# A change to a kernel

A Trainium2 kernel in Tile for eight cores. Each change is traced through the code before it is run; then its result is given, and at the end why.

## The inputs

From the reference program:

~~~python
D_MODEL = 1024
BATCH = 1
SEQ = 512
DEPTH = 2
HEAD_DIM = 64
N_HEADS = D_MODEL // HEAD_DIM
A_KV_HEADS = 4
CMP_BLOCK = 32
CMP_STRIDE = 16
CMP_HIDDEN = 256
SEL_BLOCK = 64
N_SELECT = 16
WINDOW_A = 512
QUERY_BLOCK = 128
B_KV_HEADS = 2
WINDOW_B = 128
N_A_LAYERS = max(1, DEPTH // 2)
D_FF = 2816
CONV_WIDTH = 3
ROPE_THETA = 10000.0
EPS = 1e-6
NEG = -1e30
FORCE = 1e6
A_SPLIT = [N_HEADS * HEAD_DIM] + [A_KV_HEADS * HEAD_DIM] * 6 + [3 * N_HEADS]
A_IN_COLS = sum(A_SPLIT)
kernel_name = 'hybrid_nsa_swa_sink_yoco_convffn'
_drawn_inputs = setup_float32
def setup_float32(seed: int = 0) -> dict:
    key = jax.random.key(0)
    ks = jax.random.split(key, 18)
    d = D_MODEL
    n_a = N_A_LAYERS
    n_b = DEPTH - N_A_LAYERS
    f32 = jnp.float32
    def w(k, shape, fan_in):
        return jax.random.normal(k, shape, f32) * (fan_in ** -0.5)
    def gain(k, shape):
        return 1.0 + 0.02 * jax.random.normal(k, shape, f32)
    return {
        'x': jax.random.normal(ks[0], (BATCH, SEQ, d), f32),
        'norm_attn': gain(ks[1], (DEPTH, d)),
        'norm_ffn': gain(ks[2], (DEPTH, d)),
        'a_w_in': w(ks[3], (n_a, d, A_IN_COLS), d),
        'a_cmp_pos': 0.1 * jax.random.normal(ks[4], (n_a, 2, CMP_BLOCK, HEAD_DIM), f32),
        'a_cmp_w1': w(ks[5], (n_a, 2, CMP_BLOCK * HEAD_DIM, CMP_HIDDEN), CMP_BLOCK * HEAD_DIM),
        'a_cmp_w2': w(ks[6], (n_a, 2, CMP_HIDDEN, HEAD_DIM), CMP_HIDDEN),
        'a_w_out': w(ks[7], (n_a, d, d), d),
        'kv_norm': gain(ks[8], (d,)),
        'b_w_kv': w(ks[9], (d, 2 * B_KV_HEADS * HEAD_DIM), d),
        'b_w_q': w(ks[10], (n_b, d, d), d),
        'b_sinks': jax.random.normal(ks[11], (n_b, N_HEADS), f32),
        'b_w_out': w(ks[12], (n_b, d, d), d),
        'ffn_w_in': w(ks[13], (DEPTH, d, 2 * D_FF), d),
        'ffn_conv_w': w(ks[14], (DEPTH, CONV_WIDTH, 2 * D_FF), CONV_WIDTH),
        'ffn_conv_b': 0.02 * jax.random.normal(ks[15], (DEPTH, 2 * D_FF), f32),
        'ffn_w_out': w(ks[16], (DEPTH, D_FF, d), D_FF),
        'final_norm': gain(ks[17], (d,)),
    }
def setup_float32(seed=0):
    import zlib
    import numpy as np
    out = dict(_drawn_inputs(seed))
    spreads = {}
    factors = {'norm_attn': 7.632,
     'norm_ffn': 2.674,
     'kv_norm': 8.0,
     'b_sinks': 31.344,
     'ffn_conv_b': 2.68,
     'final_norm': 8.248}
    for name, (base, spread) in spreads.items():
        noise = np.random.default_rng([zlib.crc32(name.encode()), seed]).standard_normal(out[name].shape)
        drawn = base * np.exp(spread * noise) if base else spread * noise
        out[name] = jnp.asarray(drawn.astype(out[name].dtype))
    for name, factor in factors.items():
        out[name] = (out[name] * factor).astype(out[name].dtype)
    return out
def setup_inputs():
    return {k: jnp.asarray(v).astype(jnp.bfloat16) for k, v in setup_float32(0).items()}
~~~

## The kernel

This version passes the check below.

~~~python
from contextlib import ExitStack
import numpy as np
import ml_dtypes
import concourse.bass as bass
from concourse import mybir
dt = mybir.dt
ALU = mybir.AluOpType
AF = mybir.ActivationFunctionType
AX = mybir.AxisListType
BF, F16, F32 = dt.bfloat16, dt.float16, dt.float32
P = 128
T = 4
NCH = 2
CT = T // NCH
TK = CT * 16
CW = CT * 128
G8 = [list(range(8))]
NEG = -1e30
EPS = 1e-6
RS = 64.0 / 9.0
MT = [(0, 128), (128, 128), (256, 96)]
def input_shard_spec():
    return {}
def _tables():
    half = 32
    inv = np.float32(10000.0) ** (-np.arange(half, dtype=np.float32) / np.float32(half))
    ang = np.arange(512, dtype=np.float32)[:, None] * inv[None, :]
    cos = np.cos(ang).astype(np.float32).reshape(4, 128, 32).transpose(1, 0, 2)
    sin = np.sin(ang).astype(np.float32).reshape(4, 128, 32).transpose(1, 0, 2)
    sins = np.concatenate([-sin, sin], axis=2)
    cang = (np.arange(32, dtype=np.float32) * 16 + 31)[:, None] * inv[None, :]
    ccos = np.zeros((128, 32), np.float32)
    csin = np.zeros((128, 64), np.float32)
    ccos[:32] = 0.5 * np.cos(cang)
    csin[:32, :32] = -0.5 * np.sin(cang)
    csin[:32, 32:] = 0.5 * np.sin(cang)
    row = (np.arange(128) >= 31).astype(np.float32)[:, None]
    ident = np.eye(128, dtype=np.float32)
    c32 = np.concatenate(
        [cos.reshape(128, 128), sins.reshape(128, 256), ccos, csin, row, ident], axis=1
    )
    q = np.arange(128)[:, None]
    k = np.arange(128)[None, :]
    prev = np.where(k > q, 0.0, NEG)
    cur = np.where(k <= q, 0.0, NEG)
    cm = np.zeros((128, 4, 32))
    for t in range(4):
        e = np.arange(32)[None, :] * 16 + 31
        cm[:, t, :] = np.where(e <= t * 128 + q, 0.0, NEG)
    bfm = np.concatenate([ident, prev, cur, cm.reshape(128, 128)], axis=1).astype(ml_dtypes.bfloat16)
    sel = (np.arange(128)[:, None] % 16 == np.arange(16)[None, :]).astype(np.float16)
    f16m = np.concatenate([ident.astype(np.float16), sel], axis=1)
    c16 = np.concatenate([bfm, f16m.view(ml_dtypes.bfloat16)], axis=1)
    return np.ascontiguousarray(c32), np.ascontiguousarray(c16)
def kernel(tc, ins, outs):
    nc = tc.nc
    V, S, PE, PO, SY = nc.vector, nc.scalar, nc.tensor, nc.gpsimd, nc.sync
    dbg = ins.get("_dbg", {})
    pid = SY.partition_id()
    grp = pid // 2
    grpB = pid // 4
    c32, c16 = _tables()
    c32d = nc.inline_tensor(c32, name="c32")
    c16d = nc.inline_tensor(c16, name="c16")
    with tc.sbuf_pool(name="w", bufs=1) as wp, tc.sbuf_pool(name="a", bufs=1) as ap_, \
            tc.sbuf_pool(name="r", bufs=3) as rp, \
            tc.psum_pool(name="mm", bufs=3) as pmm, tc.psum_pool(name="ps", bufs=3) as pss, \
            tc.psum_pool(name="po", bufs=1) as poo, ExitStack() as es_:
        early = ExitStack()
        ep = early.enter_context(tc.sbuf_pool(name="e", bufs=1))
        def etile(shape, d, name):
            return ep.tile(shape, d, name=name)
        def wt(shape, d, name):
            return wp.tile(shape, d, name=name)
        def mm(shape, d=F32, name="mm"):
            return pmm.tile(shape, d, name="mmt", tag="mm")
        def ds(a, n):
            return bass.ds(a, n)
        xs = [etile([P, 1024], BF, f"x{t}") for t in range(T)]
        x2 = ins["x"][0]
        wA = etile([P, 8, 518], BF, "wA")
        wv3 = ins["a_w_in"][0].rearrange("(k p) c -> p k c", p=P)
        k16 = wt([P, c16.shape[1]], BF, "k16")
        gn = wt([48, P], BF, "gn")
        def ld_wa(i):
            base = [1536, 2048, 1024, 1280, 1792, 2304][i]
            SY.dma_start(out=wA[:, :, 128 + 64 * i:192 + 64 * i], in_=wv3[:, :, ds(grp * 64 + base, 64)])
        wmt = wt([P, 512], BF, "wmt")
        V.memset(wmt[:], 0.0)
        pob = [poo.tile([P, 512], F32, name=f"pob{i}") for i in range(2)]
        def warm(n, rhs=None):
            for i in range(n):
                r_ = wmt[:, 0:128] if rhs is None else rhs
                PE.matmul(pob[0][:, 384:384 + r_.shape[-1]], wmt[:, 0:128], r_, start=True, stop=True)
        S.dma_start(out=gn[0:16, :], in_=ins["norm_attn"][:, :].rearrange("l (k p) -> (l k) p", p=P))
        S.dma_start(out=k16[:], in_=c16d[:, :])
        S.dma_start(out=xs[0][:], in_=x2[0:P, :])
        SY.dma_start(out=wA[:, :, 0:128], in_=wv3[:, :, ds(pid * 128, 128)])
        ld_wa(0)
        ld_wa(1)
        for t in (1, 2, 3):
            SY.dma_start(out=xs[t][:], in_=x2[t * P:(t + 1) * P, :])
        k32 = wt([P, c32.shape[1]], F32, "k32")
        SY.dma_start(out=k32[:], in_=c32d[:, :])
        for i in range(2, 6):
            ld_wa(i)
        SY.dma_start(out=wA[:, :, 512:518], in_=wv3[:, :, ds(pid * 6 + 2560, 6)])
        SY.dma_start(out=gn[16:32, :], in_=ins["norm_ffn"][:, :].rearrange("l (k p) -> (l k) p", p=P))
        SY.dma_start(out=gn[32:40, :], in_=ins["kv_norm"][:].rearrange("(k p) -> k p", p=P))
        SY.dma_start(out=gn[40:48, :], in_=ins["final_norm"][:].rearrange("(k p) -> k p", p=P))
        w1 = etile([P, 32, 256], BF, "w1")
        for a in range(2):
            SY.dma_start(out=w1[64 * a:64 * a + 64, :, :],
                         in_=ins["a_cmp_w1"][0, a].rearrange("(i d) h -> d i h", d=64))
        posn = wt([32, 2, 64], BF, "posn")
        SY.dma_start(out=posn[:], in_=ins["a_cmp_pos"][0].rearrange("a i d -> i a d"))
        w2 = wt([P, 2, 2, 64], BF, "w2")
        for a in range(2):
            SY.dma_start(out=w2[:, a, :, :], in_=ins["a_cmp_w2"][0, a].rearrange("(h p) d -> p h d", p=P))
        xo = [wt([TK, 1024], BF, f"xo{c}") for c in range(NCH)]
        for t in range(T):
            SY.dma_start(out=xo[t // CT][16 * (t % CT):16 * (t % CT) + 16, :], in_=x2[ds(pid * 16 + t * P, 16), :])
        wo = [wt([P, 8, 1024], BF, "wo0"), None]
        SY.dma_start(out=wo[0][:], in_=ins["a_w_out"][0].rearrange("(k p) c -> p k c", p=P))
        fin = [wt([P, 8, 704], BF, "fin0"), None]
        fout = [wt([P, 3, 1024], BF, "fout0"), None]
        cvn = wt([8, 704], BF, "cvn")
        def load_ffn(l):
            v = ins["ffn_w_in"][l].rearrange("(k p) c -> p k c", p=P)
            for s in range(2):
                SY.dma_start(out=fin[l][:, :, 352 * s:352 * s + 352], in_=v[:, :, ds(pid * 352 + 2816 * s, 352)])
            o = ins["ffn_w_out"][l]
            SY.dma_start(out=fout[l][:, 0:2, :], in_=o[ds(pid * 352, 256), :].rearrange("(k p) c -> p k c", p=P))
            SY.dma_start(out=fout[l][0:96, 2, :], in_=o[ds(pid * 352 + 256, 96), :])
        for l in range(2):
            for s in range(2):
                SY.dma_start(out=cvn[4 * l:4 * l + 3, 352 * s:352 * s + 352],
                             in_=ins["ffn_conv_w"][l][:, ds(pid * 352 + 2816 * s, 352)])
                SY.dma_start(out=cvn[4 * l + 3:4 * l + 4, 352 * s:352 * s + 352],
                             in_=ins["ffn_conv_b"][l:l + 1, ds(pid * 352 + 2816 * s, 352)])
        load_ffn(0)
        wB = wt([P, 8, 256], BF, "wB")
        SY.dma_start(out=wB[:, :, 0:128], in_=ins["b_w_q"][0].rearrange("(k p) c -> p k c", p=P)[:, :, ds(pid * 128, 128)])
        bkv = ins["b_w_kv"][:, :].rearrange("(k p) c -> p k c", p=P)
        for s in range(2):
            SY.dma_start(out=wB[:, :, 128 + 64 * s:192 + 64 * s], in_=bkv[:, :, ds(grpB * 64 + 128 * s, 64)])
        snk = wt([P, 2], BF, "snk")
        SY.dma_start(out=snk[:], in_=ins["b_sinks"][0, ds(pid * 2, 2)].partition_broadcast(P))
        identb = k16[:, 0:128]
        mprev = k16[:, 128:256]
        mcur = k16[:, 256:384]
        mband = k16[:, 128:384]
        def cmask(t):
            return k16[:, 384 + 32 * t:384 + 32 * t + 31]
        ident16 = k16[:, 512:640].bitcast(F16)
        sel = k16[:, 640:656].bitcast(F16)
        cos = k32[:, 0:128].rearrange("p (t d) -> p t d", t=4)
        sins = k32[:, 128:384].rearrange("p (t d) -> p t d", t=4)
        ccos = k32[:, 384:416]
        csin = k32[:, 416:480]
        rowv = k32[:, 480:481]
        identf = k32[:, 481:609]
        ones = wt([P, P], BF, "ones")
        V.memset(ones[:], 1.0 / 1024.0)
        gT = wt([P, 48], F32, "gT")
        def begin():
            pw = mm([P, 512])
            for i in range(8):
                PE.matmul(pw[:], wmt[:, 0:128], wmt[:], start=True, stop=True)
            pg = mm([P, 48], BF)
            PE.transpose(pg[:, 0:16], gn[0:16, :], identb[0:16, 0:16])
            S.copy(gT[:, 0:16], pg[:, 0:16])
            for k in range(8):
                S.mul(whi[:, k, :], wA[:, k, 0:256], gT[:, k:k + 1])
        cv = wt([P, 6, 8], F32, "cv")
        def gains():
            pg = mm([P, 48], BF)
            PE.transpose(pg[:], gn[:], identb[0:48, 0:48])
            S.copy(gT[:, 16:48], pg[:, 16:48])
        def conv_params():
            pc = mm([P, 6, 8], BF)
            for s in range(2):
                for m, (o, n) in enumerate(MT):
                    PE.transpose(pc[0:n, 3 * s + m, :], cvn[0:8, 352 * s + o:352 * s + o + n], identb[0:8, 0:8])
            S.copy(cv[:, 0:2, :], pc[:, 0:2, :])
            S.copy(cv[0:96, 2, :], pc[0:96, 2, :])
            S.mul(cv[:, 3:5, :], pc[:, 3:5, :], 0.5)
            S.mul(cv[0:96, 5, :], pc[0:96, 5, :], 0.5)
        def g_ap(i, w):
            return gT[:, 8 * i:8 * i + 8].unsqueeze(2).to_broadcast([P, 8, w])
        def rsqrt(out, x, n, more=False):
            y = rp.tile([P, n], F32, name="rsy", tag=f"rsy{n}", bufs=2)
            a = rp.tile([P, n], F32, name="rsa", tag=f"rsa{n}", bufs=2)
            V.tensor_scalar(out=y[:].bitcast(dt.int32), in0=x.bitcast(dt.int32), scalar1=-0.5, scalar2=1597463007.0,
                            op0=ALU.mult, op1=ALU.add)
            V.tensor_tensor(out=a[:], in0=y[:], in1=y[:], op=ALU.mult)
            V.tensor_tensor(out=a[:], in0=a[:], in1=x, op=ALU.mult)
            V.scalar_tensor_tensor(out=a[:], in0=a[:], scalar=-10.0 / 3.0, in1=a[:], op0=ALU.add, op1=ALU.mult)
            V.scalar_tensor_tensor(out=y[:] if more else out, in0=a[:], scalar=5.0, in1=y[:], op0=ALU.add, op1=ALU.mult)
            if more:
                V.tensor_tensor(out=a[:], in0=y[:], in1=y[:], op=ALU.mult)
                V.scalar_tensor_tensor(out=a[:], in0=a[:], scalar=-0.5 / RS, in1=x, op0=ALU.mult, op1=ALU.mult)
                V.scalar_tensor_tensor(out=out, in0=a[:], scalar=1.5, in1=y[:], op0=ALU.add, op1=ALU.mult)
        xT = [etile([P, 8, P], BF, f"xT{t}") for t in range(T)]
        ssq = wt([P, T], F32, "ssq")
        rstd = wt([P, T], F32, "rstd")
        hrstd = wt([P, T], F32, "hrstd")
        msq = wt([P, T], F32, "msq")
        whi = etile([P, 8, 256], F16, "whi")
        wlo = etile([P, 8, 256], F16, "wlo")
        wvv = etile([P, 8, 262], F16, "wvv")
        def x_t(t):
            pt = mm([P, 8, P], BF)
            for k in range(8):
                PE.transpose(pt[:, k, :], xs[t][:, k * P:(k + 1) * P], identb)
            V.tensor_copy(xT[t][:], pt[:])
        def gram(t):
            pgm = mm([P, P])
            for k in range(8):
                PE.matmul(pgm[:], xT[t][:, k, :], xT[t][:, k, :], start=k == 0, stop=k == 7)
            jk = rp.tile([P, P], F16, name="jk", tag="jk", bufs=1)
            V.scalar_tensor_tensor(out=jk[:], in0=pgm[:], scalar=1.0 / 1024.0, in1=identb, op0=ALU.mult, op1=ALU.mult,
                                   accum_out=ssq[:, t:t + 1])
        def rst(t):
            sl = slice(t, t + 2)
            V.tensor_scalar(out=msq[:, sl], in0=ssq[:, sl], scalar1=EPS, scalar2=RS, op0=ALU.add, op1=ALU.mult)
            rsqrt(rstd[:, sl], msq[:, sl], 2, more=True)
            V.tensor_scalar(out=hrstd[:, sl], in0=rstd[:, sl], scalar1=0.5, scalar2=None, op0=ALU.mult)
        def mk_wlo():
            for k in range(8):
                V.scalar_tensor_tensor(out=wlo[:, k, :], in0=wA[:, k, 0:256], scalar=gT[:, k:k + 1], in1=whi[:, k, :],
                                       op0=ALU.mult, op1=ALU.subtract)
        def scale_v():
            for k in range(8):
                S.mul(wvv[:, k, :], wA[:, k, 256:518], gT[:, k:k + 1])
        cosr = etile([P, T, 32], F32, "cosr")
        sinr = etile([P, T, 64], F32, "sinr")
        qA = [wt([P, 2, P], F16, f"qA{t}") for t in range(T)]
        kT = wt([P, 4, 512], F16, "kT")
        vsb = [wt([P, 256], F16, f"vsb{t}") for t in range(T)]
        gates = [wt([P, 6], F32, f"gates{t}") for t in range(T)]
        kv = wt([P, 544], F16, "kv")
        pas = [None] * T
        def proj_qk(ts, ks=range(8)):
            for t in ts:
                if ks[0] == 0:
                    pas[t] = pss.tile([P, 4, 2, 32], F32, name="pas", tag="s") if t < 3 else mm([P, 4, 2, 32])
            for k in ks:
                for w in (whi, wlo):
                    for t in ts:
                        PE.matmul(pas[t][:], xT[t][:, k, :], w[:, k, :], start=k == 0 and w is whi, stop=k == 7 and w is wlo)
        QK = {}
        def rope_a(t):
            PO.tensor_scalar(out=cosr[:, t, :], in0=cos[:, t, :], scalar1=rstd[:, t:t + 1], scalar2=None, op0=ALU.mult)
            PO.tensor_scalar(out=sinr[:, t, :], in0=sins[:, t, :], scalar1=rstd[:, t:t + 1], scalar2=None, op0=ALU.mult)
            pa = pas[t]
            t1 = rp.tile([P, 4, 2, 32], F32, name="t1", tag="t1", bufs=2)
            t2 = rp.tile([P, 4, 2, 32], F32, name="t2", tag="t2", bufs=2)
            cb = cosr[:, t, :].unsqueeze(1).unsqueeze(1).to_broadcast([P, 4, 2, 32])
            V.tensor_tensor(out=t1[:], in0=pa[:], in1=cb, op=ALU.mult)
            for hf in range(2):
                V.tensor_tensor(out=t2[:, :, hf, :], in0=pa[:, :, 1 - hf, :],
                                in1=sinr[:, t, 32 * hf:32 * hf + 32].unsqueeze(1).to_broadcast([P, 4, 32]), op=ALU.mult)
            sm = ep.tile([P, 4, 64], F32, name="sm", tag="sm", bufs=2)
            V.tensor_tensor(out=sm[:], in0=t1[:].rearrange("p h s d -> p h (s d)"),
                            in1=t2[:].rearrange("p h s d -> p h (s d)"), op=ALU.add)
            qk = ep.tile([P, 12, 64], F16, name="qk", tag="qk", bufs=2)
            ksb = sm[:, 2:4, :].unsqueeze(2).to_broadcast([P, 2, 2, 64])
            khi = qk[:, 4:8, :].rearrange("p (b u) d -> p b u d", u=2)
            klo = qk[:, 8:12, :].rearrange("p (b u) d -> p b u d", u=2)
            S.copy(qk[:, 0:4:2, :], sm[:, 0:2, :])
            S.copy(khi, ksb)
            PO.tensor_tensor(out=qk[:, 1:4:2, :], in0=sm[:, 0:2, :], in1=qk[:, 0:4:2, :], op=ALU.subtract)
            for u in range(2):
                PO.tensor_tensor(out=klo[:, :, u, :], in0=sm[:, 2:4, :], in1=khi[:, :, u, :], op=ALU.subtract)
            QK[t] = qk
        def rope_t(t):
            qk = QK[t]
            pq = mm([P, 6, P], F16)
            for i in range(6):
                PE.transpose(pq[:, i, :], qk[:, 2 * i:2 * i + 2, :].rearrange("p a d -> p (a d)"), ident16)
            S.mul(qA[t][:], pq[:, 0:2, :], 0.125)
            V.tensor_copy(kT[:, :, t * P:(t + 1) * P], pq[:, 2:6, :])
        def proj_v(t):
            pv = mm([P, 262])
            for k in range(8):
                PE.matmul(pv[:], xT[t][:, k, :], wvv[:, k, :], start=k == 0, stop=k == 7)
            V.tensor_scalar(out=vsb[t][:, 0:128], in0=pv[:, 0:128], scalar1=rstd[:, t:t + 1], scalar2=None, op0=ALU.mult)
            S.mul(vsb[t][:, 128:256], pv[:, 128:256], rstd[:, t:t + 1])
            th = rp.tile([P, 6], F32, name="gth", tag="gth")
            S.activation(th[:], pv[:, 256:262], AF.Tanh, scale=hrstd[:, t:t + 1])
            V.tensor_scalar(out=gates[t][:], in0=th[:], scalar1=0.5, scalar2=0.5, op0=ALU.mult, op1=ALU.add)
            if t == 0:
                V.tensor_scalar(out=gates[t][:, 0:6:3], in0=gates[t][:, 0:6:3], scalar1=rowv, scalar2=None, op0=ALU.mult)
        def pk_t(t):
            pk = mm([P, P], F16)
            PE.transpose(pk[:], vsb[t][:, 0:128], ident16)
            V.tensor_copy(kv[:, t * P:(t + 1) * P], pk[:])
        hb = wt([P, 4], F32, "hb")
        z = wt([P, 4, 31], F32, "z")
        zz = wt([P, 4, 31], F32, "zz")
        hid = wt([P, 4, 31], F16, "hid")
        vcc = wt([31, 64], F16, "vcc")
        c1 = wt([31, 2, 32], F32, "c1")
        c2 = wt([31, 2, 32], F32, "c2")
        kcd = wt([31, 64], F32, "kcd")
        kcx = wt([31, 4, 64], F16, "kcx")
        kccT = wt([P, 2, 31], F16, "kccT")
        def compress():
            ppos = mm([P, 32], BF)
            PE.transpose(ppos[:], posn[:].rearrange("i a d -> i (a d)"), identb[0:32, 0:32])
            V.tensor_copy(kv[:, 512:544], ppos[:])
            phids = [mm([P, 2, 33]) for _ in range(2)]
            for hf in range(2):
                for i in range(32):
                    for a in range(2):
                        o = 64 * a
                        PE.matmul(phids[a][:, hf, :], w1[o:o + 64, i, hf * P:hf * P + P],
                                  kv[o:o + 64, i:i + 16 * 32 + 1:16], start=i == 0, stop=i == 31)
            CM["phids"] = phids
        CM = {}
        def compress_a():
            phids = CM["phids"]
            for a in range(2):
                V.tensor_copy(hb[:, 2 * a:2 * a + 2], phids[a][:, :, 32])
                V.tensor_tensor(out=z[:, 2 * a:2 * a + 2, :], in0=phids[a][:, :, 0:31],
                                in1=hb[:, 2 * a:2 * a + 2].unsqueeze(2).to_broadcast([P, 2, 31]), op=ALU.add)
            V.tensor_tensor(out=zz[:], in0=z[:], in1=z[:], op=ALU.mult)
            V.tensor_scalar(out=zz[:], in0=zz[:], scalar1=0.044715, scalar2=1.0, op0=ALU.mult, op1=ALU.add)
            V.tensor_tensor(out=zz[:], in0=zz[:], in1=z[:], op=ALU.mult)
            S.activation(zz[:], zz[:], AF.Tanh, scale=0.7978845608028654)
            V.scalar_tensor_tensor(out=hid[:], in0=zz[:], scalar=1.0, in1=z[:], op0=ALU.add, op1=ALU.mult)
        def compress_b():
            pkc = mm([P, 2, 2, 32])
            for a in range(2):
                for hf in range(2):
                    PE.matmul(pkc[0:31, a, :, :], hid[:, 2 * a + hf, :], w2[:, a, hf, :], start=hf == 0, stop=hf == 1)
            S.mul(vcc[:], pkc[0:31, 1, :, :].rearrange("p s d -> p (s d)"), 0.5)
            V.tensor_tensor(out=c1[:], in0=pkc[0:31, 0, :, :], in1=ccos[0:31, :].unsqueeze(1).to_broadcast([31, 2, 32]), op=ALU.mult)
            for hf in range(2):
                V.tensor_tensor(out=c2[:, hf, :], in0=pkc[0:31, 0, 1 - hf, :], in1=csin[0:31, 32 * hf:32 * hf + 32], op=ALU.mult)
            V.tensor_tensor(out=kcd[:], in0=c1[:].rearrange("p s d -> p (s d)"), in1=c2[:].rearrange("p s d -> p (s d)"), op=ALU.add)
            kcb = kcd[:].unsqueeze(1).to_broadcast([31, 2, 64])
            V.tensor_copy(kcx[:, 0:2, :], kcb)
            V.tensor_tensor(out=kcx[:, 2:4, :], in0=kcb, in1=kcx[:, 0:2, :], op=ALU.subtract)
        def compress_c():
            pkt = mm([P, 2, 32], F16)
            for i in range(2):
                PE.transpose(pkt[:, i, 0:31], kcx[:, 2 * i:2 * i + 2, :].rearrange("p a d -> p (a d)"), ident16[0:31, 0:31])
            V.tensor_copy(kccT[:], pkt[:, :, 0:31])
        gB = wt([P, 8, 256], F16, "gB")
        snf = wt([P, 2], F32, "snf")
        nsnk = wt([P, 2], F32, "nsnk")
        def scale_b():
            for k in range(8):
                PO.tensor_scalar(out=gB[:, k, 0:128], in0=wB[:, k, 0:128], scalar1=gT[:, 8 + k:9 + k], scalar2=None, op0=ALU.mult)
                PO.tensor_scalar(out=gB[:, k, 128:256], in0=wB[:, k, 128:256], scalar1=gT[:, 32 + k:33 + k], scalar2=None, op0=ALU.mult)
            PO.tensor_copy(snf[:], snk[:])
            PO.tensor_scalar(out=nsnk[:], in0=snk[:], scalar1=-1.0, scalar2=None, op0=ALU.mult)
        flip = [0]
        def evac(out, in_):
            flip[0] ^= 1
            if flip[0]:
                V.tensor_copy(out, in_)
            else:
                S.copy(out, in_)
        def pv_unit(po, units, vs):
            n = len(units)
            kn = units[0][2]
            pe_ = mm([P, 512], F16)
            for i, (E, o, kn) in enumerate(units):
                PE.transpose(pe_[0:kn, i * P:i * P + P], E[:, o:o + kn], ident16)
            es = rp.tile([P, 512], F16, name="es", tag="es", bufs=3)
            evac(es[0:kn, 0:n * P], pe_[0:kn, 0:n * P])
            for i, (dst, v, st, sp) in enumerate(vs):
                PE.matmul(dst, es[0:kn, i * P:i * P + P], v, start=st, stop=sp)
        osb = [[wt([P, 8, CT, 16], F16, f"osb{l}{c}") for c in range(NCH)] for l in range(2)]
        A = {}
        def sc(t, g):
            nk = (t + 1) * P
            if t not in A:
                den = rp.tile([P, 2, 3], F32, name="den", tag="den", bufs=4)
                nm = rp.tile([P, 2, 3], F32, name="nm", tag="nm", bufs=4)
                po = pob[t % 2][:, 0:384].rearrange("p (h b d) -> p h b d", h=2, b=3)
                A[t] = (den, nm, po, {}, {})
            den, nm, po, Es, _ = A[t]
            per = max(1, 512 // nk)
            us = [(h, br) for br in (1, 2) for h in range(2)][g * per:(g + 1) * per]
            ps = pss.tile([P, 512], F32, name="psS", tag="s")
            for i, (h, br) in enumerate(us):
                pp = ps[:, i * nk:(i + 1) * nk]
                PE.matmul(pp, qA[t][:, h, :], kT[:, br - 1, 0:nk], start=True, stop=False)
                PE.matmul(pp, qA[t][:, h, :], kT[:, br + 1, 0:nk], start=False, stop=False)
                PE.matmul(ps[:, (i + 1) * nk - P:(i + 1) * nk], identb, mcur, start=False, stop=True)
            nmu = rp.tile([P, 4], F32, name="nmu", tag="nmu", bufs=6)
            V.tensor_reduce(out=nmu[:, 0:len(us)], in_=ps[:, 0:len(us) * nk].rearrange("p (u k) -> p u k", k=nk),
                            axis=AX.X, op=ALU.max, negate=True)
            for i, (h, br) in enumerate(us):
                E = rp.tile([P, 512], F16, name="E", tag="E", bufs=8)
                S.activation(E[:, 0:nk], ps[:, i * nk:(i + 1) * nk], AF.Exp, bias=nmu[:, i:i + 1], accum_out=den[:, h, br:br + 1])
                Es[h, br] = E
        def et(t, u):
            den, nm, po, Es, es_ = A[t]
            h, br = u % 2, 1 + u // 2
            pe_ = mm([P, 512], F16)
            for b in range(t + 1):
                PE.transpose(pe_[:, b * P:b * P + P], Es[h, br][:, b * P:b * P + P], ident16)
            es = rp.tile([P, 512], F16, name="es", tag="es", bufs=3)
            evac(es[:, 0:(t + 1) * P], pe_[:, 0:(t + 1) * P])
            es_[u] = es
        def pv(t, u):
            den, nm, po, Es, es_ = A[t]
            h, br = u % 2, 1 + u // 2
            for b in range(t + 1):
                PE.matmul(po[:, h, br, :], es_[u][:, b * P:b * P + P], vsb[b][:, 64 * (br + 1):64 * (br + 2)], start=b == 0, stop=b == t)
        def cs(t):
            den, nm, po, Es, es_ = A[t]
            ps = pss.tile([P, 2, 31], F32, name="psC", tag="s")
            for h in range(2):
                PE.matmul(ps[:, h, :], qA[t][:, h, :], kccT[:, 0, :], start=True, stop=False)
                PE.matmul(ps[:, h, :], qA[t][:, h, :], kccT[:, 1, :], start=False, stop=False)
                PE.matmul(ps[:, h, :], identb, cmask(t), start=False, stop=True)
            V.tensor_reduce(out=nm[:, 0:2, 0], in_=ps[:], axis=AX.X, op=ALU.max, negate=True)
            E = rp.tile([P, 2, 32], F16, name="Ec", tag="Ec", bufs=4)
            for h in range(2):
                S.activation(E[:, h, 0:31], ps[:, h, :], AF.Exp, bias=nm[:, h, 0:1], accum_out=den[:, h, 0:1])
            Es["c"] = E
        def ce(t):
            den, nm, po, Es, es_ = A[t]
            pe_ = mm([P, 512], F16)
            for h in range(2):
                PE.transpose(pe_[0:31, h * P:h * P + P], Es["c"][:, h, 0:31], ident16)
            es = rp.tile([31, 256], F16, name="esc", tag="esc", bufs=2)
            evac(es[:], pe_[0:31, 0:256])
            es_["c"] = es
            r = rp.tile([P, 2, 3], F32, name="r", tag="r")
            V.reciprocal(r[:], den[:])
            V.tensor_tensor(out=r[:], in0=r[:], in1=gates[t][:].rearrange("p (h b) -> p h b", b=3), op=ALU.mult)
            es_["r"] = r
        def cp(t):
            den, nm, po, Es, es_ = A[t]
            for h in range(2):
                PE.matmul(po[:, h, 0, :], es_["c"][:, h * P:h * P + P], vcc[:, :], start=True, stop=True)
            o3 = rp.tile([P, 2, 3, 64], F32, name="o3", tag="o3", bufs=1)
            V.tensor_tensor(out=o3[:], in0=po, in1=es_["r"][:].unsqueeze(3).to_broadcast([P, 2, 3, 64]), op=ALU.mult)
            oa = rp.tile([P, 2, 64], F32, name="oa", tag="oa", bufs=2)
            V.tensor_tensor(out=oa[:], in0=o3[:, :, 0, :], in1=o3[:, :, 1, :], op=ALU.add)
            on = rp.tile([P, 2, 64], F16, name="on", tag="on", bufs=2)
            V.tensor_tensor(out=on[:], in0=oa[:], in1=o3[:, :, 2, :], op=ALU.add)
            es_["on"] = on
        def ot(t):
            o_t(0, t, A[t][4]["on"])
        def o_t(l, t, on):
            pt = mm([P, 8, 16], F16)
            PE.transpose(pt[:].rearrange("p s j -> p (s j)"), on[:].rearrange("p h d -> p (h d)"), ident16)
            S.copy(osb[l][t // CT][:, :, t % CT, :], pt[:])
        def exchange(dst, src, **kw):
            with tc.collective(replica_groups=G8, shared_outs=[dst], sems=1) as cc:
                inc = cc.remote_dma_broadcast_einops(dst, src, remote_sem=cc.sems[0], **kw)
                cc.wait_inc(cc.sems[0], inc, acquire=[dst])
        orv = [[wt([P, 8, TK], F16, f"orv{l}{c}") for c in range(NCH)] for l in range(2)]
        hsb = [wt([P, 8, TK], F32, f"hsb{c}") for c in range(NCH)]
        evy = [wt([P, 8, 8, CT, 16], F16, f"evy{c}") for c in range(NCH)]
        prv = [wt([P, CT, 1024], F16, f"prv{c}") for c in range(NCH)]
        def ex_o(l, c):
            exchange(orv[l][c][:], osb[l][c][:].rearrange("p s t j -> p s (t j)"), rearrange="R p S f -> S p R f")
        def ex_h(c, hn):
            exchange(evy[c][:].rearrange("p r k t j -> p r (k t j)"), hn[:].rearrange("p k f -> p (k f)"), repeat="R p f -> S p R f")
        NM = {}
        def norm_a(c, gi):
            hsrc = hsb[c][:]
            sq = rp.tile([P, 8, TK], BF, name="sq", tag="sq", bufs=2)
            S.activation(sq[:], hsrc, AF.Square)
            hg = hsrc
            if gi is not None:
                hgt = rp.tile([P, 8, TK], F32, name="hg", tag="hg", bufs=2)
                V.tensor_tensor(out=hgt[:], in0=hsrc, in1=g_ap(gi, TK), op=ALU.mult)
                hg = hgt[:]
            NM[c] = (sq, hg)
        def norm_b(c, odt):
            sq, hg = NM[c]
            pz = mm([P, TK])
            for k in range(8):
                PE.matmul(pz[:], ones[:], sq[:, k, :], start=k == 0, stop=k == 7)
            rs = rp.tile([P, TK], F32, name="rs", tag="rs", bufs=2)
            ms = rp.tile([P, TK], F32, name="ms", tag="ms", bufs=2)
            V.tensor_scalar(out=ms[:], in0=pz[:], scalar1=EPS, scalar2=RS, op0=ALU.add, op1=ALU.mult)
            rsqrt(rs[:], ms[:], TK)
            hn = rp.tile([P, 8, TK], odt, name="hn", tag="hn" if odt == F16 else "ho", bufs=2)
            V.tensor_tensor(out=hn[:], in0=hg, in1=rs[:].unsqueeze(1).to_broadcast([P, 8, TK]), op=ALU.mult)
            return hn
        def nb(c):
            ex_h(c, norm_b(c, F16))
        def op(l, c):
            ph = mm([P, 8, TK])
            for d in range(8):
                for r_ in range(8):
                    PE.matmul(ph[:, d, :], wo[l][:, r_, d * P:(d + 1) * P], orv[l][c][:, r_, :],
                              start=r_ == 0, stop=l == 1 and r_ == 7)
                if l == 0:
                    PE.matmul(ph[:, d, :], xo[c][:, d * P:(d + 1) * P], identb[0:TK, 0:TK], start=False, stop=True)
            if l == 0:
                S.copy(hsb[c][:], ph[:])
            else:
                V.tensor_tensor(out=hsb[c][:], in0=ph[:], in1=hsb[c][:], op=ALU.add)
            norm_a(c, 2 + l)
        u16 = [wt([P, 514], F16, f"u{m}") for m in range(6)]
        for m in range(6):
            PO.memset(u16[m][:, 0:2], 0.0)
        ACTS = {}
        def ffn_in(l, c, ms=(0, 1, 2)):
            acts = ACTS.setdefault((l, c), [])
            for m in ms:
                o, n = MT[m]
                cc = []
                for s in range(2):
                    mi = 3 * s + m
                    pu = mm([P, CT, 8, 16])
                    for k in range(8):
                        PE.matmul(pu[0:n], fin[l][:, k, 352 * s + o:352 * s + o + n],
                                  evy[c][:, :, k, :, :].rearrange("p r t j -> p t r j"), start=k == 0, stop=k == 7)
                    pf = pu[0:n].rearrange("p t r j -> p (t r j)")
                    u = u16[mi]
                    S.copy(u[0:n, 2 + c * CW:2 + (c + 1) * CW], pf)
                    def cw(i):
                        return cv[0:n, mi, 4 * l + i:4 * l + i + 1]
                    t0 = rp.tile([P, CW], F32, name="t0", tag="t0", bufs=4)
                    S.activation(t0[0:n], pf, AF.Identity, bias=cw(3), scale=cw(2))
                    V.scalar_tensor_tensor(out=t0[0:n], in0=u[0:n, 1 + c * CW:1 + (c + 1) * CW], scalar=cw(1), in1=t0[0:n],
                                           op0=ALU.mult, op1=ALU.add)
                    co = rp.tile([P, CW], F16, name="co", tag="co", bufs=3)
                    V.scalar_tensor_tensor(out=co[0:n], in0=u[0:n, c * CW:(c + 1) * CW], scalar=cw(0), in1=t0[0:n],
                                           op0=ALU.mult, op1=ALU.add)
                    cc.append(co)
                th = rp.tile([P, CW], F16, name="th", tag="th", bufs=2)
                S.activation(th[0:n], cc[0][0:n], AF.Tanh, scale=0.5)
                sg = rp.tile([P, CW], F16, name="sg", tag="sg", bufs=2)
                V.scalar_tensor_tensor(out=sg[0:n], in0=th[0:n], scalar=1.0, in1=cc[0][0:n], op0=ALU.add, op1=ALU.mult)
                act = rp.tile([P, CW], F16, name=f"act{m}", tag=f"act{m}", bufs=2)
                V.tensor_tensor(out=act[0:n], in0=sg[0:n], in1=cc[1][0:n], op=ALU.mult)
                acts.append(act)
        PT = {}
        def fo_(l, c, tts=(0, 1)):
            acts = ACTS[l, c]
            if tts[0] == 0:
                PT[l, c] = rp.tile([P, CT, 1024], F16, name="part", tag="part", bufs=2)
            part = PT[l, c]
            for tt in tts:
                for hf in range(2):
                    pp = pss.tile([P, 512], F32, name="pp", tag="s")
                    for m, (o, n) in enumerate(MT):
                        PE.matmul(pp[:], acts[m][0:n, tt * P:(tt + 1) * P], fout[l][0:n, m, hf * 512:hf * 512 + 512],
                                  start=m == 0, stop=m == 2)
                    evac(part[:, tt, hf * 512:hf * 512 + 512], pp[:])
            if tts[-1] == CT - 1:
                exchange(prv[c][:], part[:], rearrange="R (S j) t d -> S (R j) t d")
        def rd(c, gi=None):
            ph = mm([P, 8, CT, 16])
            for d in range(8):
                for tt in range(CT):
                    PE.matmul(ph[:, d, tt, :], prv[c][:, tt, d * P:(d + 1) * P], sel, start=True, stop=True)
            V.tensor_tensor(out=hsb[c][:], in0=ph[:].rearrange("p k t j -> p k (t j)"), in1=hsb[c][:], op=ALU.add)
            norm_a(c, gi)
        qTB = [wt([P, P], F16, f"qTB{t}") for t in range(T)]
        kTB = wt([P, 512], F16, "kTB")
        vB = [wt([P, 64], F16, f"vB{t}") for t in range(T)]
        QB = {}
        def pj(c):
            for tt in range(CT):
                t = c * CT + tt
                pb = mm([P, 4, 2, 32])
                ht = rp.tile([P, 8, 8, 16], F16, name="ht", tag="ht", bufs=2)
                V.tensor_copy(ht[:], evy[c][:, :, :, tt, :].rearrange("p r k j -> p k r j"))
                for k in range(8):
                    PE.matmul(pb[:], ht[:, k, :, :].rearrange("p r j -> p (r j)"), gB[:, k, :], start=k == 0, stop=k == 7)
                QB[t] = pb
            for tt in range(CT):
                t = c * CT + tt
                pb = QB[t]
                t1 = rp.tile([P, 4, 2, 32], F32, name="t1", tag="t1", bufs=2)
                t2 = rp.tile([P, 4, 2, 32], F32, name="t2", tag="t2", bufs=2)
                V.tensor_tensor(out=t1[:, 0:3], in0=pb[:, 0:3],
                                in1=cos[:, t, :].unsqueeze(1).unsqueeze(1).to_broadcast([P, 3, 2, 32]), op=ALU.mult)
                for hf in range(2):
                    V.tensor_tensor(out=t2[:, 0:3, hf, :], in0=pb[:, 0:3, 1 - hf, :],
                                    in1=sins[:, t, 32 * hf:32 * hf + 32].unsqueeze(1).to_broadcast([P, 3, 32]), op=ALU.mult)
                S.copy(vB[t][:], pb[:, 3, :, :].rearrange("p s d -> p (s d)"))
                qk = rp.tile([P, 4, 64], F16, name="qkB", tag="qkB")
                a1 = t1[:].rearrange("p h s d -> p h (s d)")
                a2 = t2[:].rearrange("p h s d -> p h (s d)")
                V.tensor_tensor(out=qk[:, 0:3, :], in0=a1[:, 0:3, :], in1=a2[:, 0:3, :], op=ALU.add)
                V.tensor_copy(qk[:, 3, :], qk[:, 2, :])
                QB[t] = qk
        def trb(c):
            for tt in range(CT):
                t = c * CT + tt
                qk = QB[t]
                pq = mm([P, 2, P], F16)
                for i in range(2):
                    PE.transpose(pq[:, i, :], qk[:, 2 * i:2 * i + 2, :].rearrange("p a d -> p (a d)"), ident16)
                S.mul(qTB[t][:], pq[:, 0, :], 0.125)
                V.tensor_copy(kTB[:, t * P:(t + 1) * P], pq[:, 1, :])
        AB = {}
        def sb(c):
            den = rp.tile([P, 4], F32, name="denB", tag="denB")
            nm = rp.tile([P, 4], F32, name="nmB", tag="nmB")
            es = rp.tile([P, 4], F32, name="esB", tag="esB")
            Es = []
            for tt in range(CT):
                t = c * CT + tt
                b0 = max(t - 1, 0)
                n = (t + 1 - b0) * P
                u = 2 * tt
                ps = [pss.tile([P, 512], F32, name="psS", tag="s") if (tt, h) != (1, 1) else mm([P, 512]) for h in range(2)]
                for h in range(2):
                    hs = slice(64 * h, 64 * h + 64)
                    PE.matmul(ps[h][:, 0:n], qTB[t][hs, :], kTB[hs, b0 * P:(t + 1) * P], start=True, stop=False)
                for h in range(2):
                    PE.matmul(ps[h][:, 0:n], identb, mband if t else mcur, start=False, stop=True)
                for h in range(2):
                    V.tensor_reduce(out=nm[:, u + h:u + h + 1], in_=ps[h][:, 0:n], axis=AX.X, op=ALU.max, negate=True)
                V.tensor_tensor(out=nm[:, u:u + 2], in0=nm[:, u:u + 2], in1=nsnk[:], op=ALU.min)
                E = rp.tile([P, 512], F16, name="E", tag="E", bufs=8)
                for h in range(2):
                    S.activation(E[:, h * n:h * n + n], ps[h][:, 0:n], AF.Exp, bias=nm[:, u + h:u + h + 1],
                                 accum_out=den[:, u + h:u + h + 1])
                V.tensor_tensor(out=es[:, u:u + 2], in0=snf[:], in1=nm[:, u:u + 2], op=ALU.add)
                Es.append(E)
            S.activation(es[:], es[:], AF.Exp)
            V.tensor_tensor(out=den[:], in0=den[:], in1=es[:], op=ALU.add)
            r = rp.tile([P, 4], F32, name="rB", tag="rB")
            V.reciprocal(r[:], den[:])
            AB[c] = (r, Es)
        def pvb(c, w=0):
            r, Es = AB[c]
            st = []
            for tt in range(CT):
                t = c * CT + tt
                nb_ = 2 if t else 1
                n = 2 * nb_
                pe_ = mm([P, 512], F16)
                for i in range(n):
                    PE.transpose(pe_[:, i * P:i * P + P], Es[tt][:, i * P:i * P + P], ident16)
                es = rp.tile([P, 512], F16, name="es", tag="es", bufs=3)
                if tt == 0:
                    V.tensor_copy(es[:, 0:n * P], pe_[:, 0:n * P])
                else:
                    S.copy(es[:, 0:n * P], pe_[:, 0:n * P])
                st.append((t, nb_, es))
            warm(w)
            ons = []
            for t, nb_, es in st:
                po = pob[t % 2][:, 0:128].rearrange("p (h d) -> p h d", h=2)
                for h in range(2):
                    for i in range(nb_):
                        b = t - nb_ + 1 + i
                        PE.matmul(po[:, h, :], es[:, (h * nb_ + i) * P:(h * nb_ + i + 1) * P], vB[b][:], start=i == 0, stop=i == nb_ - 1)
                on = rp.tile([P, 2, 64], F16, name="on", tag="on", bufs=2)
                V.tensor_tensor(out=on[:], in0=po, in1=r[:, 2 * (t % CT):2 * (t % CT) + 2].unsqueeze(2).to_broadcast([P, 2, 64]), op=ALU.mult)
                ons.append((t, on))
            warm(w)
            for t, on in ons:
                o_t(1, t, on)
            ex_o(1, c)
        FN = {}
        def fa(c):
            FN[c] = norm_b(c, BF)
        def fb(c):
            ho = FN[c]
            fn = lps["lp"].tile([16, CT, 1024], BF, name="fn", tag="fn", bufs=2)
            for tt in range(CT):
                pf = mm([16, 1024], BF)
                for d in range(8):
                    PE.transpose(pf[:, d * P:(d + 1) * P], ho[:, d, tt * 16:tt * 16 + 16], identb)
                evac(fn[:, tt, :], pf[:])
            exchange(lps["fo"][c][:], fn[:], repeat="R j t d -> S (R j) t d")
            SY.dma_start(out=outs[0][0].rearrange("(t p) d -> p t d", p=P)[:, c * CT:(c + 1) * CT, :], in_=lps["fo"][c][:])
        lps = {}
        def late():
            early.close()
            lp = es_.enter_context(tc.sbuf_pool(name="l", bufs=1, reuse_waits="tile"))
            lps["lp"] = lp
            wo[1] = lp.tile([P, 8, 1024], BF, name="wo1")
            fin[1] = lp.tile([P, 8, 704], BF, name="fin1")
            fout[1] = lp.tile([P, 3, 1024], BF, name="fout1")
            lps["fo"] = [lp.tile([P, CT, 1024], BF, name=f"fo{c}") for c in range(NCH)]
            SY.dma_start(out=wo[1][:], in_=ins["b_w_out"][0].rearrange("(k p) c -> p k c", p=P))
        def late2():
            g = orv[0][0][:, 0, 0:1]
            for d in (fin[1][:, 0, 0:1], fin[1][:, 0, 352:353], fout[1][:, 0, 0:1], fout[1][:, 2, 0:1]):
                V.tensor_copy(d, g)
            load_ffn(1)
        with tc.manual_schedule(engines={mybir.EngineType.PE}):
            begin()
            x_t(0)
            warm(10)
            x_t(1)
            mk_wlo()
            proj_qk((0, 1), range(0, 4))
            x_t(2)
            gram(0)
            gram(1)
            rst(0)
            x_t(3)
            scale_v()
            proj_qk((0, 1), range(4, 8))
            gram(2)
            gram(3)
            rst(2)
            rope_a(0)
            proj_v(0)
            proj_v(1)
            rope_a(1)
            pk_t(0)
            proj_v(2)
            rope_t(0)
            pk_t(1)
            proj_v(3)
            rope_t(1)
            pk_t(2)
            with tc.high_priority():
                pk_t(3)
            sc(0, 0)
            gains()
            compress()
            with tc.high_priority():
                compress_a()
            sc(1, 0)
            proj_qk((2,), range(0, 4))
            et(0, 0)
            et(0, 1)
            sc(1, 1)
            proj_qk((2,), range(4, 8))
            rope_a(2)
            with tc.high_priority():
                compress_b()
            pv(0, 0)
            et(0, 2)
            pv(0, 1)
            et(0, 3)
            proj_qk((3,), range(0, 4))
            pv(0, 2)
            with tc.high_priority():
                compress_c()
            et(1, 0)
            pv(0, 3)
            et(1, 1)
            proj_qk((3,), range(4, 8))
            with tc.high_priority():
                cs(0)
            with tc.high_priority():
                cs(1)
            pv(1, 0)
            et(1, 2)
            pv(1, 1)
            et(1, 3)
            with tc.high_priority():
                ce(0)
            with tc.high_priority():
                ce(1)
            pv(1, 2)
            pv(1, 3)
            rope_t(2)
            with tc.high_priority():
                cp(0)
            with tc.high_priority():
                cp(1)
            rope_a(3)
            sc(2, 0)
            sc(2, 1)
            with tc.high_priority():
                ot(0)
            with tc.high_priority():
                ot(1)
            ex_o(0, 0)
            rope_t(3)
            late()
            sc(2, 2)
            et(2, 0)
            et(2, 1)
            sc(2, 3)
            pv(2, 0)
            et(2, 2)
            late2()
            pv(2, 1)
            sc(3, 0)
            et(2, 3)
            scale_b()
            with tc.high_priority():
                op(0, 0)
            sc(3, 1)
            pv(2, 2)
            cs(2)
            cs(3)
            with tc.high_priority():
                nb(0)
            pv(2, 3)
            et(3, 0)
            sc(3, 2)
            ce(2)
            pv(3, 0)
            et(3, 1)
            cp(2)
            sc(3, 3)
            pv(3, 1)
            et(3, 2)
            ce(3)
            pv(3, 2)
            et(3, 3)
            ot(2)
            pv(3, 3)
            cp(3)
            ot(3)
            ex_o(0, 1)
            conv_params()
            ffn_in(0, 0, (0,))
            op(0, 1)
            nb(1)
            ffn_in(0, 0, (1, 2))
            ffn_in(0, 1, (0,))
            fo_(0, 0)
            ffn_in(0, 1, (1, 2))
            rd(0)
            nb(0)
            fo_(0, 1)
            warm(20)
            pj(0)
            rd(1)
            trb(0)
            warm(6)
            nb(1)
            sb(0)
            warm(16)
            pvb(0, 8)
            warm(8)
            pj(1)
            op(1, 0)
            trb(1)
            nb(0)
            sb(1)
            warm(16)
            pvb(1, 8)
            warm(12)
            ffn_in(1, 0, (0,))
            op(1, 1)
            nb(1)
            ffn_in(1, 0, (1, 2))
            ffn_in(1, 1, (0,))
            fo_(1, 0)
            ffn_in(1, 1, (1, 2))
            rd(0, 5)
            fo_(1, 1, (0,))
            fo_(1, 1, (1,))
            fa(0)
            fb(0)
            rd(1, 5)
            warm(8)
            fa(1)
            warm(16)
            fb(1)
~~~

## The check

Each version is built for the chip and then run in the instruction-level simulator with its race detector on. The run must end, and the outputs must be finite and agree with the reference within bounds. A version can fail by a data race, a semaphore race, a deadlock, NaN or inf, wrong values, a read of memory that it has not written, or a refusal by the build. The simulator fills memory that was never written with NaN and refuses most reads of bytes that still belong to an earlier tile. Tile gives a tile its slot at its first write; tiles of one tag take their slots in the order in which the code first writes them, while other ready work may be reordered; a deadlock over slots is found when the kernel is built.

## Change 1, to the kernel above

~~~diff
--- before.py
+++ after.py
@@ -125,10 +125,10 @@
         fin = [wt([P, 8, 704], BF, "fin0"), None]
         fout = [wt([P, 3, 1024], BF, "fout0"), None]
         cvn = wt([8, 704], BF, "cvn")
-        def load_ffn(l):
+        def load_in(l, s):
             v = ins["ffn_w_in"][l].rearrange("(k p) c -> p k c", p=P)
-            for s in range(2):
-                SY.dma_start(out=fin[l][:, :, 352 * s:352 * s + 352], in_=v[:, :, ds(pid * 352 + 2816 * s, 352)])
+            SY.dma_start(out=fin[l][:, :, 352 * s:352 * s + 352], in_=v[:, :, ds(pid * 352 + 2816 * s, 352)])
+        def load_out(l):
             o = ins["ffn_w_out"][l]
             SY.dma_start(out=fout[l][:, 0:2, :], in_=o[ds(pid * 352, 256), :].rearrange("(k p) c -> p k c", p=P))
             SY.dma_start(out=fout[l][0:96, 2, :], in_=o[ds(pid * 352 + 256, 96), :])
@@ -138,7 +138,9 @@
                              in_=ins["ffn_conv_w"][l][:, ds(pid * 352 + 2816 * s, 352)])
                 SY.dma_start(out=cvn[4 * l + 3:4 * l + 4, 352 * s:352 * s + 352],
                              in_=ins["ffn_conv_b"][l:l + 1, ds(pid * 352 + 2816 * s, 352)])
-        load_ffn(0)
+        load_in(0, 0)
+        load_in(0, 1)
+        load_out(0)
         wB = wt([P, 8, 256], BF, "wB")
         SY.dma_start(out=wB[:, :, 0:128], in_=ins["b_w_q"][0].rearrange("(k p) c -> p k c", p=P)[:, :, ds(pid * 128, 128)])
         bkv = ins["b_w_kv"][:, :].rearrange("(k p) c -> p k c", p=P)
@@ -491,14 +493,19 @@
             return hn
         def nb(c):
             ex_h(c, norm_b(c, F16))
-        def op(l, c):
-            ph = mm([P, 8, TK])
-            for d in range(8):
+        PH = {}
+        def op(l, c, ds_=range(8)):
+            if ds_[0] == 0:
+                PH[l, c] = mm([P, 8, TK])
+            ph = PH[l, c]
+            for d in ds_:
                 for r_ in range(8):
                     PE.matmul(ph[:, d, :], wo[l][:, r_, d * P:(d + 1) * P], orv[l][c][:, r_, :],
                               start=r_ == 0, stop=l == 1 and r_ == 7)
                 if l == 0:
                     PE.matmul(ph[:, d, :], xo[c][:, d * P:(d + 1) * P], identb[0:TK, 0:TK], start=False, stop=True)
+            if ds_[-1] != 7:
+                return
             if l == 0:
                 S.copy(hsb[c][:], ph[:])
             else:
@@ -676,6 +683,7 @@
             exchange(lps["fo"][c][:], fn[:], repeat="R j t d -> S (R j) t d")
             SY.dma_start(out=outs[0][0].rearrange("(t p) d -> p t d", p=P)[:, c * CT:(c + 1) * CT, :], in_=lps["fo"][c][:])
         lps = {}
+        wo1v = ins["b_w_out"][0].rearrange("(k p) c -> p k c", p=P)
         def late():
             early.close()
             lp = es_.enter_context(tc.sbuf_pool(name="l", bufs=1, reuse_waits="tile"))
@@ -684,12 +692,19 @@
             fin[1] = lp.tile([P, 8, 704], BF, name="fin1")
             fout[1] = lp.tile([P, 3, 1024], BF, name="fout1")
             lps["fo"] = [lp.tile([P, CT, 1024], BF, name=f"fo{c}") for c in range(NCH)]
-            SY.dma_start(out=wo[1][:], in_=ins["b_w_out"][0].rearrange("(k p) c -> p k c", p=P))
+            SY.dma_start(out=wo[1][:, 0:4, :], in_=wo1v[:, 0:4, :])
         def late2():
             g = orv[0][0][:, 0, 0:1]
-            for d in (fin[1][:, 0, 0:1], fin[1][:, 0, 352:353], fout[1][:, 0, 0:1], fout[1][:, 2, 0:1]):
+            for d in (wo[1][:, 4, 0:1], fin[1][:, 0, 0:1]):
                 V.tensor_copy(d, g)
-            load_ffn(1)
+            SY.dma_start(out=wo[1][:, 4:8, :], in_=wo1v[:, 4:8, :])
+            load_in(1, 0)
+        def late3():
+            g = evy[0][:, 0, 0, 0, 0:1]
+            for d in (fin[1][:, 0, 352:353], fout[1][:, 0, 0:1], fout[1][:, 2, 0:1]):
+                V.tensor_copy(d, g)
+            load_in(1, 1)
+            load_out(1)
         with tc.manual_schedule(engines={mybir.EngineType.PE}):
             begin()
             x_t(0)
@@ -786,33 +801,39 @@
             sc(3, 0)
             et(2, 3)
             scale_b()
-            with tc.high_priority():
-                op(0, 0)
+            op(0, 0, range(0, 2))
+            cs(2)
+            cs(3)
+            op(0, 0, range(2, 4))
             sc(3, 1)
             pv(2, 2)
-            cs(2)
-            cs(3)
+            op(0, 0, range(4, 6))
+            et(3, 0)
+            pv(2, 3)
+            ce(2)
+            with tc.high_priority():
+                op(0, 0, range(6, 8))
+            sc(3, 2)
             with tc.high_priority():
                 nb(0)
-            pv(2, 3)
-            et(3, 0)
-            sc(3, 2)
-            ce(2)
+            late3()
             pv(3, 0)
             et(3, 1)
             cp(2)
             sc(3, 3)
+            ce(3)
             pv(3, 1)
             et(3, 2)
-            ce(3)
+            conv_params()
             pv(3, 2)
             et(3, 3)
             ot(2)
+            warm(8)
             pv(3, 3)
             cp(3)
+            warm(12)
             ot(3)
             ex_o(0, 1)
-            conv_params()
             ffn_in(0, 0, (0,))
             op(0, 1)
             nb(1)
~~~

### Trace

1. The hunks, in order.
   - `load_ffn` becomes `load_in(l, s)` and `load_out(l)`, touching `fin` and `fout`.
   - The call for layer 0 becomes `load_in(0, 0)`, `load_in(0, 1)`, `load_out(0)`.
   - `op` takes `ds_` and keeps its "mm" PSUM tile in `PH` across calls; it returns early unless the last d is 7.
   - `wo1v` is a view of `b_w_out`; `late` loads only k 0..3 of `wo[1]`.
   - `late2` gates and loads k 4..7 of `wo[1]` and columns 0..351 of `fin[1]`. New `late3` gates on `evy[0]`, then loads columns 352..703 and `fout[1]`.
   - The schedule splits `op(0, 0)` into four parts, moves `cs(2)`, `cs(3)`, `et(3,0)`, `ce(2)`, `ce(3)` and `conv_params`, and adds `late3()`, `warm(8)` and `warm(12)`.

2. Layer 0 loads. The three calls emit the same four DMAs in the same order as `load_ffn(0)`. No other call to `load_ffn` remains: `late2` and `late3` together replace `load_ffn(1)`. Closed.

3. `op` with default arguments. `range(8)[0]` is 0 and `range(8)[-1]` is 7, so `op(0,1)`, `op(1,0)` and `op(1,1)` allocate, multiply and finish as before. For the split: `range(0,2)` allocates and returns, since its last is 1; (2,4) and (4,6) fetch `PH[0, 0]` and return; (6,8) ends in 7 and runs `S.copy(hsb[c][:], ph[:])` and `norm_a`. All d from 0 to 7 are covered once. `ds_` does not hide the helper `ds`.

4. Does spreading the groups break accumulation? `ph` is 8 x 32 fp32, 1024 bytes, in one bank. For each d, nine matmuls run: `start=r_ == 0`, then the `xo` matmul with `stop=True`. The cuts fall between d values, so no group is open across a cut. By the Trainium skill's PSUM page a first matmul clears written-bits over its bank, not data. Starting d = 2 therefore leaves the sums of d = 0 and 1 in place, and they receive no more adds. Work in between goes to other tiles, each padded to a bank. Closed.

5. Can the held `ph` starve the "mm" tag, which has three slots? PE order is fixed by the manual schedule: `et(2,3)` takes a slot, `ph` the next, then `cs`, `sc` and `pv` take none. `et(3,0)` takes one and `ce(2)` takes one. Before `op(0, 0, range(6, 8))` the demands after `ph` are thus two, with `et(2,3)` older. In the worst case `ph`, `et(3,0)` and `ce(2)` hold all three, and `ce(2)` needs only `evac` of `et(2,3)`. That evacuation writes an `es` slot and waits on nothing later. `ph` then completes without a new slot, `S.copy` frees it, and `pz` of `nb(0)` comes after. No cycle.

6. Does `et(3,0)` before `pv(2,3)` exhaust `es` (three slots)? Live sets: after `et(2,3)`, u2 and u3 of t = 2; `pv(2,2)` frees u2; `et(3,0)` gives u3 and one of t = 3; `pv(2,3)` frees u3. From there each `et` is preceded by the `pv` before it, so at most two are live. Closed.

7. The "s" tag, three slots: `sc(3,0)`, `cs(2)`, `cs(3)`, `sc(3,1)`, `sc(3,2)`, `sc(3,3)`. Each is released by a max and exponentials. The exponentials need E slots (8): the four of t = 2 and the four of t = 3 make eight, once those of t = 0 and 1 are consumed by their `et` calls, all earlier. `Ec` has four slots for four tiles. `A[3]` is created by `sc(3,0)`, which precedes `cs(3)`. Closed.

8. Do the softmax denominators exist when read? `ce(2)` runs `V.reciprocal(r[:], den[:])` over six columns; `sc(2,0..3)` and `cs(2)` precede it. `ce(3)` moved up, but stands directly after `sc(3, 3)`, which writes the last column (h = 1, br = 2); `cs(3)` is earlier. `esc` has two slots: t = 2 and t = 3, with `cp(2)` before `ce(3)`. `r` is likewise within three. All six columns are written.

9. `cp(2)` multiplies the whole `po` of t = 2. `pv(2,0)` to `pv(2,3)` all precede it. For t = 3 `pv(3,3)` precedes `cp(3)`. Closed.

10. New `warm` calls write `pob[0][:, 384:512]` with `start=True`, clearing the bits of that bank. Which accumulation is open in `pob[0]`? t = 2 lives there (`pob[t % 2]`), and its groups all ended with `cp(2)`, earlier in PE order. t = 3 is in `pob[1]`. Data in columns 0..383 is untouched. The V read of `cp(2)` is on the same bank as the warm write, a collision pair by the Trainium skill's PSUM page. The framework orders two engines on one bank within a tensor, and the PE has already passed `ot(2)`, which needs the `on` computed from that read. Closed by `ot(2)` standing before `warm(8)`.

11. `conv_params` earlier: it reads `cvn`, loaded at the start, and `identb`; it writes `cv`, read first in `ffn_in(0, 0, (0,))`, later still. Its "mm" tile is evacuated by four S instructions with no dependency on later work. Rows above 95 of the third group are not read.

12. `wo[1]` in two halves. `late` writes k 0..3; `late2` writes k 4 column 0 by V, then the DMA covers k 4..7. The V seed is overwritten by a DMA declared after it, a write-after-write on a tracked tile. `fin[1]` halves: columns 0..351 in `late2`, 352..703 in `late3`. `fout[1]` rows 0..127 for k 0 and 1, rows 0..95 for k 2; readers use `0:n` with n = 96. Complete before `ffn_in(1, ...)` and `fo_(1, ...)`.

13. Reuse of the early pool. `late()` comes after `rope_t(3)`; `proj_v(3)`, `compress` and `rope_a(3)` are before it. The later first write of `fout[1]` is still a write to its own tile, after the same early readers. How `reuse_waits="tile"` works inside is not printed; `fin[1]` keeps a V write as first write, as does `fout[1]`.

14. `late3` source: `evy[0][:, 0, 0, 0, 0:1]` has shape [P, 1], in SBUF, F16 to BF on V, legal. Who writes it? `nb(0)` directly before runs `ex_h(0, ...)`, whose `cc.wait_inc(..., acquire=[dst])` covers all of `evy[0]`. So it is not a read of unwritten bytes.

15. Could that V wait close a cross-core cycle? V stalls until all cores have sent `hn`; each send needs that core's `norm_b`, which needs `op(0,0)` and earlier exchanges. Nothing in it needs `late3` or the loads behind it on SY. Does the next remote write into `evy[0]`, in the `nb(0)` after `rd(0)`, race the new read? It is a tracked read of the shared output, as `ffn_in` reads are, and that exchange needs every core's `fo_(0, 0)` parts. How the ready signal is formed is left out, but the read is declared before the exchange on the same tile.

16. Forecast. Slots, banks and denominators close. The riskiest new access is the V read of `evy[0]` in `late3`, closed by `acquire=[dst]` in `exchange`; next is the held `ph`, closed by the two "mm" demands inside its span. A pass is expected.

Verdict before the run: it passes the check (chance of passing: 90 in 100).

### Result

The version passed the check.

## Why change 1 passed

A near version read memory that it had not written, or went out of bounds:

~~~text
concourse.bass_interp.WorkerFailure: Worker process crashed during simulation: 1 (exit code 1), 2 (exit code 1), 3 (exit code 1), 4 (exit code 1), 5 (exit code 1), 6 (exit code 1), 7 (exit code 1), 8 (exit code 1)
Worker 1 raised RuntimeError: Attempt to read data for sbuf tensor den_1051 (id: 179) accessed memory that's partially uninitialized
(The other workers' errors are in this exception's `raised`, and on stderr.)
~~~

From that version to this one:

~~~diff
--- before.py
+++ after.py
@@ -821,6 +821,6 @@
             et(3, 1)
             cp(2)
+            sc(3, 3)
             ce(3)
-            sc(3, 3)
             pv(3, 1)
             et(3, 2)
~~~

The place that could most easily break is the early `ce(3)`. It runs `V.reciprocal(r[:], den[:])`, which reads all six columns of `den`, and those come from five calls. `cs(3)` writes `den[:, h, 0:1]` for both heads. At t = 3, nk is 512 and `per` is 1, so each `sc(3, g)` writes one column, and g = 3 takes (h, br) = (1, 2). The line that keeps the read right is `sc(3, 3)`, placed directly before `ce(3)`.

The near version has those two lines swapped. Its reciprocal is traced before the last `accum_out=den[:, h, br:br + 1]`, so Tile has no earlier write of that column for the read to wait on. `den` has `bufs=4` and four tiles are made, so the t = 3 tile finds no older one in its slot. The message says that a read of `den_1051` met memory that is "partially uninitialized", which fits five columns written and one not. It names no t, but the two versions differ only in the order of `ce(3)` and `sc(3, 3)`, and the other order passed, so the tile is that of t = 3.

The deciding rule comes from the code and the message: every column must be written, in traced order, before the whole-tile read. Before the change, `ce(3)` stood after `et(3, 2)`, hence also after `sc(3, 3)`.

On a chip. No chip run of this version is shown, and a pass in the simulator leaves that open.

The trace in hindsight. The forecast was right. Step 8 decided it: `ce(3)` "stands directly after `sc(3, 3)`, which writes the last column (h = 1, br = 2)", the dependency the near version broke. Recounted: nine matmuls per d and 1024 bytes in step 4; two later "mm" demands beside `ph` in step 5; eight E tiles in step 7; four S evacuations in step 11. The pass settles, for the check, the doubts about the "mm" slots and the `late3` wait. Step 13 rested on the unseen working of `reuse_waits="tile"`, and step 15 on the unseen ready signal.

To carry over. When a consumer that reads a whole tile is moved earlier in a hand-ordered schedule, list every call that writes a part of that tile and check that each still stands before it; a partial write placed after the read gives the scheduler nothing to wait for.
